# A change to a kernel

A Trainium2 kernel in Tile. Each change is traced through the code before it is run; then its result is given, and at the end why.

## The inputs

From the reference program:

~~~python
D_MODEL = 1024
BATCH = 1
SEQ = 512
DEPTH = 2
MIX_WIDTH = D_MODEL
PLE_DIM = 256
QBLOCK = 128
EPS = 1e-6
W_A = MIX_WIDTH // 4
POOL_WINDOWS = (2, 4, 8, 16)
N_POOL_GROUPS = 4
POOL_GC = W_A // N_POOL_GROUPS
W_B = MIX_WIDTH - W_A
DV_B = 128
H_B = W_B // DV_B
DK_B = DV_B // 2
B_ROT = DK_B // 4
ROPE_THETA = 500000.0
W_C = MIX_WIDTH // 2
DV_C = 128
H_C = W_C // DV_C
D_NOPE = 128
D_ROPE = 64
DQK_C = D_NOPE + D_ROPE
Q_LORA = 256
KV_LORA = 128
MLA_THETA = 10000.0
W_D = MIX_WIDTH - W_C
DK_D = 128
DV_D = 128
H_D = W_D // DV_D
CONV_K = 4
CHUNK = 64
CONV_CH = H_D * (2 * DK_D + DV_D)
EVEN_WIDTHS = (W_A, W_A, 2 * H_B * DK_B, 2 * H_B * DK_B, H_B * DV_B, W_B)
ODD_WIDTHS = (Q_LORA, KV_LORA, D_ROPE, W_C, CONV_CH, H_D, H_D, W_D)
N_MIXERS = 2
N_META = 16
BLOCK = 128
NEG_INF = -1e30
FOX_HEADS = 16
FOX_HEAD_DIM = D_MODEL // FOX_HEADS
FOX_IN = 3 * D_MODEL + FOX_HEADS
FOX_FORGET_BIAS = 2.0
HG_HEADS = 8
HG_KEY_DIM = 128
HG_VAL_DIM = D_MODEL // HG_HEADS
TOP_K = 2
def setup_inputs(seed=0):
    out = dict(first_inputs(seed))
    for name, value in second_inputs(seed + 1).items():
        if name != "x":
            out[name + "_2"] = value
    return out
def setup_inputs(seed=0):
    import zlib
    import numpy as np
    out = dict(_drawn_inputs(seed))
    spreads = {}
    factors = {'ev_pool_scale': 7.374,
     'ev_q_norm': 5.483,
     'ev_k_norm': 5.06,
     'ev_subln': 4.211,
     'od_q_a_norm': 8.0,
     'od_kv_a_norm': 8.0,
     'od_q_norm': 8.0,
     'od_k_norm': 8.0,
     'od_a_log': 2.766,
     'od_o_norm': 7.001,
     'meta_tokens_2': 3.446,
     'fox_norm_2': 6.846,
     'fox_b_f_2': 4.09,
     'fox_q_norm_2': 6.543,
     'fox_k_norm_2': 8.0,
     'hg_norm_2': 5.93,
     'hg_b_f_2': 29.049,
     'hg_lb_logits_2': 4.099,
     'hg_o_norm_2': 8.0,
     'moe_norm_2': 3.715,
     'moe_b_grp_2': 8.0,
     'moe_b_rt_2': 5.928}
    for name, (base, spread) in spreads.items():
        noise = np.random.default_rng([zlib.crc32(name.encode()), seed]).standard_normal(out[name].shape)
        drawn = base * np.exp(spread * noise) if base else spread * noise
        out[name] = jnp.asarray(drawn.astype(out[name].dtype))
    for name, factor in factors.items():
        out[name] = (out[name] * factor).astype(out[name].dtype)
    return out
~~~

## The kernel

This version passes the check below. Parts that the changes do not touch are left out, as marked.

~~~python
import math
from contextlib import ExitStack, contextmanager
import numpy as np
import concourse.bass as bass
import concourse.tile as tile
from concourse import mybir
from concourse._compat import with_exitstack
F32 = mybir.dt.float32
F32R = mybir.dt.float32r
BF = mybir.dt.bfloat16
I32 = mybir.dt.int32
AF = mybir.ActivationFunctionType
ALU = mybir.AluOpType
AX = mybir.AxisListType
PSUM = bass.MemoryType.PSUM
EPS = 1e-6
NEG = -1.0e30
P = 128
D = 1024
def bc(ap, shape):
    return ap.to_broadcast(shape)
class Kern:
    def __init__(self, ctx, tc, A, out):
        self.ctx, self.tc, self.nc, self.A, self.out = ctx, tc, tc.nc, A, out
# ... lines 25 to 31 stand in the diff
    def pool(self, name, bufs=1, **kw):
        return self.tc.tile_pool(name=name, bufs=bufs, reuse_waits="tile", **kw)
    def consts(self):
        nc, c = self.nc, self.const
        with self.pool("ctmp", 1) as t, self.pool("cps", 2, space=PSUM) as ps:
            io = t.tile([P, P], F32, name="io")
            nc.gpsimd.iota(io, pattern=[[1, P]], base=0, channel_multiplier=-1, allow_small_or_imprecise_dtypes=True)
            self.ident = c.tile([P, P], F32, name="ident")
            nc.vector.tensor_scalar(self.ident, io, 0.0, None, op0=ALU.is_equal)
            self.identb = c.tile([P, P], BF, name="identb")
            nc.vector.tensor_copy(self.identb, self.ident)
            self.maskU = c.tile([P, P], BF, name="maskU")
# ... lines 44 to 94 left out
        nc, A = self.nc, self.A
# ... lines 96 to 148 left out
    def rstd(self, pool, ss, n, name, eps=EPS):
# ... lines 150 to 155 left out
        for _ in range(3):
# ... lines 157 to 163 left out
    def split(self, hi, lo, src, hi_eng="act", lo_eng="pool"):
# ... lines 165 to 174 left out
        at = 0
# ... lines 176 to 181 left out
        per = min(nk, self.wcols // nw)
        sub = max(1, 1024 // nw)
        for k0 in range(0, nk, per):
# ... lines 185 to 196 left out
    def proj_tm(self, xh, xl, toks, W, n0, nw, evac, K=D, tile_outer=False):
        nc = self.nc
        nk = K // P
        def step(o, k, wh, wl, t0, tw):
            nc.tensor.matmul(o, xh[:, k, t0:t0 + tw], wh, start=(k == 0), stop=False)
            nc.tensor.matmul(o, xh[:, k, t0:t0 + tw], wl, start=False, stop=False)
            nc.tensor.matmul(o, xl[:, k, t0:t0 + tw], wh, start=False, stop=(k == nk - 1))
        if tile_outer:
            ws = list(self.w_stream(W, K, n0, nw))
            for i, (t0, tw) in enumerate(toks):
                ps = self.psmm.tile([P, 512], F32, name="mm")
                for k, wh, wl in ws:
                    step(ps[:tw, :nw], k, wh, wl, t0, tw)
                evac(i, ps[:tw, :nw])
            return
        ps = [self.psmm.tile([P, 512], F32, name="mm") for _ in toks]
        for k, wh, wl in self.w_stream(W, K, n0, nw):
            for i, (t0, tw) in enumerate(toks):
                step(ps[i][:tw, :nw], k, wh, wl, t0, tw)
        for i, (t0, tw) in enumerate(toks):
            evac(i, ps[i][:tw, :nw])
    def proj_fm(self, xh, xl, cuts, W, n0, nw, evac, K=D):
        nc = self.nc
        nk = K // P
        fs = [(f, min(P, nw - f)) for f in range(0, nw, P)]
        if not isinstance(cuts[0], list):
            cuts = [cuts] * len(fs)
        ps = [[self.psmm.tile([P, 512], F32, name="mm") for _ in cuts[a]] for a in range(len(fs))]
        for k, wh, wl in self.w_stream(W, K, n0, nw):
            for a, (f, fw) in enumerate(fs):
                for b, (t0, tw) in enumerate(cuts[a]):
                    o = ps[a][b][:fw, :tw]
                    nc.tensor.matmul(o, wh[:, f:f + fw], xh[:, k, t0:t0 + tw], start=(k == 0), stop=False)
                    nc.tensor.matmul(o, wh[:, f:f + fw], xl[:, k, t0:t0 + tw], start=False, stop=False)
                    nc.tensor.matmul(o, wl[:, f:f + fw], xh[:, k, t0:t0 + tw], start=False, stop=(k == nk - 1))
        for a, (f, fw) in enumerate(fs):
            for b, (t0, tw) in enumerate(cuts[a]):
                evac(a, b, ps[a][b][:fw, :tw])
    def to_fm(self, pool, src, nk, gain, xh, xl, tag, meta=None, kout=0, pst=None):
# ... lines 236 to 240 left out
            pt = pst.tile([P, 512], F32, name="tp")
# ... lines 242 to 246 left out
            pm = pst.tile([P, 512], F32, name="tp")
# ... lines 248 to 252 left out
    def evac_split(self, ps, hi, lo, g=None):
        nc = self.nc
        if g is None:
            nc.scalar.activation(hi, ps, AF.Copy)
            nc.vector.tensor_sub(lo, ps, hi.bitcast(F32))
        else:
            nc.scalar.activation(hi, ps, AF.Copy, scale=g)
            nc.vector.scalar_tensor_tensor(lo, ps, g, hi.bitcast(F32), op0=ALU.mult, op1=ALU.subtract)
    def norm_fm(self, pool, gname, xh, xl, tag, meta=False):
        nc = self.nc
        ss = pool.tile([P, 5], F32, name=tag + "ss")
# ... lines 264 to 345 left out
        cc, s2, half = self.rope[which]
# ... lines 347 to 353 left out
    def attn_scores_exp(self, pool, mms, n, tag, sums, bufs=3):
# ... lines 355 to 359 left out
        nm = pool.tile([P, 1], F32, name=tag + "nm", bufs=4)
# ... lines 361 to 365 left out
        nc, A, tc = self.nc, self.A, self.tc
        W = A["ev_w_in"][0]
        toks = [(i * P, P) for i in range(4)]
# ... lines 369 to 378 left out
            xh = xp.tile([P, 8, 512], F32R, name="xh")
            xl = xp.tile([P, 8, 512], F32R, name="xl")
# ... lines 381 to 401 left out
            og = sc.tile([P, 4, 6, 128], F32, name="og")
# ... lines 403 to 407 left out
                        def ev(i, ps):
                            if i % 2:
                                nc.scalar.activation(zf[:, i], ps, AF.Copy)
                            else:
                                nc.vector.tensor_copy(zf[:, i], ps)
                        self.proj_tm(xh, xl, toks, W, 512 + 768 * which + 384 * grp, 384, ev)
                        sq = wk.tile([P, 4, 6, 64], F32, name="sq", bufs=1)
                        ss = wk.tile([P, 4, 6], F32, name="ss")
# ... lines 416 to 426 left out
                            pt = self.pstp.tile([P, 512], F32, name="tp")
# ... lines 428 to 438 left out
                        def ev(i, ps):
                            if i % 2:
                                nc.scalar.activation(vt[i], ps, AF.Copy)
                            else:
                                nc.vector.tensor_copy(vt[i], ps)
# ... lines 444 to 449 left out
                            sm = wk.tile([P, 2], F32, name="sm", bufs=4)
# ... lines 451 to 462 left out
                            pt = self.pstp.tile([P, 512], F32, name="tp")
                            for j in range(i + 1):
                                nc.tensor.transpose(pt[:, j * P:(j + 1) * P], a[:, j * P:(j + 1) * P], self.ident)
                            aT = wk.tile([P, 512], F32, name="aT")
# ... lines 467 to 488 left out
                            t = wk.tile([P, 384], F32, name="gt", bufs=3)
# ... lines 490 to 537 left out
                    mh, ml = xp.tile([P, 8, 512], F32R, name="xh"), xp.tile([P, 8, 512], F32R, name="xl")
                    for a in range(2):
                        pa = self.psmm.tile([P, 512], F32, name="mm")
# ... lines 541 to 545 left out
                        pt = self.pstp.tile([P, 512], F32, name="tp")
# ... lines 547 to 561 left out
    def ple_proj(self, li, pool):
        nc, A = self.nc, self.A
        toks = [(i * P, P) for i in range(4)]
        pp = pool.tile([P, 4, D], F32, name="pp")
        wsp = getattr(self, "wsp", None)
        with self.pool("p_k", 1) as wk, self.pool("p_w", 2) as self.wsp:
# ... lines 568 to 575 left out
            for n0 in range(0, D, 512):
                def ev(i, ps):
                    nc.scalar.activation(pp[:, i, n0:n0 + 512], ps, AF.Copy, scale=0.5)
                self.proj_tm(pth, ptl, toks, A["ple_w_proj"][li], n0, 512, ev, K=256)
        self.wsp = wsp
        return pp
    def odd_layer(self):
        nc, A, tc = self.nc, self.A, self.tc
        W = A["od_w_in"][0]
        toks = [(i * P, P) for i in range(4)]
        alt = lambda i, dst, src: (nc.scalar.activation(dst, src, AF.Copy) if i % 2 else nc.vector.tensor_copy(dst, src))
        with ExitStack() as es:
            po = lambda name, bufs=1, **kw: es.enter_context(self.pool(name, bufs, **kw))
            sc = po("o_sc")
            keep = ExitStack()
# ... lines 591 to 597 stand in the diff
            xp = ro("o_x", 1, side="right")
            self.wsp = ro("o_wsp", 2, side="right")
            self.psmm = ro("o_mm", 4, space=PSUM)
            self.pstp = ro("o_tp", 2, space=PSUM)
            self.pss = ro("o_s", 1, space=PSUM)
            self.psn = ro("o_n1", 1, space=PSUM)
            xh = xp.tile([P, 8, 512], F32R, name="xh")
            xl = xp.tile([P, 8, 512], F32R, name="xl")
# ... lines 606 to 608 left out
            gn = sc.tile([P, 1], F32, name="o_gn")
# ... lines 610 to 623 left out
            cqh, cql = kp.tile([P, 2, 512], F32R, name="cqh"), kp.tile([P, 2, 512], F32R, name="cql")
            ckh, ckl = kp.tile([P, 1, 512], F32R, name="ckh"), kp.tile([P, 1, 512], F32R, name="ckl")
            self.lvl = self.level_masks(kp, 6, True, F32)
            kr = kp.tile([P, 4, 1, 64], F32, name="kr")
            ss1 = kp.tile([P, 4, 3], F32, name="ss1")
            with self.pool("o_p1", 2) as wk:
# ... lines 630 to 635 left out
                    sq = wk.tile([P, 512], F32, name="sq1")
# ... lines 637 to 652 left out
                    t = wk.tile([P, 512], F32, name="sq1")
# ... lines 654 to 656 left out
                    t = wk.tile([P, 512], F32, name="sq1")
                    nc.scalar.activation(t, ps, AF.Tanh, scale=0.5)
                    nc.vector.scalar_tensor_tensor(cg[a], t, 1.0, ps, op0=ALU.add, op1=ALU.mult)
                def conv(c):
                    def ev_c(a, b, ps):
                        f = 4 * c + a
                        x = wk.tile([P, 515], F32, name="cx", bufs=4)
                        nc.gpsimd.memset(x[:, 0:3], 0.0)
                        alt(1, x[:, 3:], ps)
                        y = (qT, kT, vT)[c][:, a]
                        nc.vector.tensor_scalar(y, x[:, 0:512], self.col("conv", f), None, op0=ALU.mult)
                        for j in range(1, 4):
                            nc.vector.scalar_tensor_tensor(y, x[:, j:j + 512], self.col("conv", 12 * j + f), y,
                                                           op0=ALU.mult, op1=ALU.add)
                        t = wk.tile([P, 512], F32, name="sq1")
                        self.silu2(y, t)
                    self.proj_fm(xh, xl, [(0, 512)], W, 960 + 512 * c, 512, ev_c)
# ... lines 674 to 689 stand in the diff
                nc.vector.tensor_scalar(n2[:, :, 1], n2[:, :, 1], 4.0 * EPS, None, op0=ALU.add)
                self.l2 = self.rstd(kp, n2, 1.0, "l2", eps=0.0)
            rs_.close()
            mx = ExitStack()
            mo = lambda name, bufs=1, **kw: mx.enter_context(self.pool(name, bufs, **kw))
            self.wraw, self.wcols, self.wsp = raw1, 768, wsp1
            self.psmm = self.pss = mo("o_mm1", 3, space=PSUM)
            self.stag = "mm"
            self.pstp = mo("o_tp1", 1, space=PSUM)
# ... lines 699 to 707 stand in the diff
            self.raw_pool(es, "o_raw2", 4)
            xp = po("o_x2", 1, side="right")
            self.wsp = po("o_wsp2", 4, side="right")
            self.psmm = po("o_mm2", 4, space=PSUM)
            self.pstp = po("o_tp2", 2, space=PSUM)
            pp = self.ple_proj(1, po("o_pp"))
            mh, ml = xp.tile([P, 8, 512], F32R, name="xh"), xp.tile([P, 8, 512], F32R, name="xl")
            for h in range(4):
                self.split(mh[:, h, :], ml[:, h, :], cg[h], lo_eng="dve")
            self.to_fm(sc, [od[:, i].rearrange("p a b -> p (a b)") for i in range(4)], 4, lambda k: on2, mh, ml, "of", kout=4)
# ... lines 718 to 724 stand in the diff
        qn = [wk.tile([P, 512], F32, name=f"qn{h}") for h in range(2)]
        kn = [wk.tile([P, 512], F32, name=f"kn{h}") for h in range(2)]
        qr = wk.tile([P, 512], F32, name="qr")
        krT = wk.tile([P, 512], F32, name="krT")
        vt = wk.tile([P, 4, 2, P], F32, name="vt", bufs=2)
        for which in range(2):
            w = (192, P)[which]
            z = wk.tile([P, 4, 2, 192], F32, name="zq", bufs=2)[:, :, :, 0:w]
            def ev(i, ps):
                if which == 0:
                    alt(i, z[:, i], ps.rearrange("p (a b) -> p a b", a=2))
                else:
                    pv = ps.rearrange("p (h a b) -> p h a b", h=2, a=2)
                    alt(i, z[:, i], pv[:, :, 0, :])
                    alt(i + 1, vt[:, i], pv[:, :, 1, :])
# ... lines 740 to 760 left out
            for a in range(3):
                pt = self.pstp.tile([P, 512], F32, name="tp")
                for i in range(4):
                    src = z[:, i, a, 0:P] if a < 2 else ro[:, i].rearrange("p a b -> p (a b)")
                    nc.tensor.transpose(pt[:, i * P:(i + 1) * P], src, self.ident)
                if which == 0 and a < 2:
# ... lines 767 to 772 stand in the diff
            for i in range(4):
                n = P * (i + 1)
                sm = wk.tile([P, 1], F32, name="sm", bufs=2)
# ... lines 776 to 781 left out
                pt = self.pstp.tile([P, 512], F32, name="tp")
                for j in range(i + 1):
                    nc.tensor.transpose(pt[:, j * P:(j + 1) * P], p[:, j * P:(j + 1) * P], self.ident)
                aT = wk.tile([P, 512], F32, name="aT", bufs=2)
# ... lines 786 to 794 left out
        T = lambda name: kp.tile([P, 4, 4], F32, name=name)
        W = lambda name: wk.tile([P, 4, 4], F32, name=name, bufs=1)
# ... lines 797 to 818 left out
    def delta(self, wk, qT, kT, vT, od, dg):
# ... lines 820 to 822 left out
        T = lambda name: wk.tile([P, 4, 4], F32, name=name)
# ... lines 824 to 829 left out
        S = wk.tile([P, 4, P], F32, name="S")
        nc.vector.memset(S, 0.0)
        mb = lambda m: bc(m[:, None, :], [P, 4, P])
# ... lines 833 to 845 stand in the diff
            for h in range(4):
                nc.scalar.activation(gt[:, h], gt[:, h], AF.Exp, bias=ngc[:, i, h:h + 1])
                nc.scalar.activation(L[:, h], L[:, h], AF.Exp, bias=gc[:, i, h:h + 1], scale=-1.0)
            nc.gpsimd.tensor_mul(qd, qT[:, :, sl], qd)
# ... lines 850 to 854 left out
            for h in range(4):
                nc.vector.scalar_tensor_tensor(L[:, h], pkk[:, h], b2[:, i, h:h + 1], L[:, h], op0=ALU.mult, op1=ALU.mult)
            nc.vector.tensor_mul(gt, pqk, gt)
            pk, pv = PS(), PS()
            for h in range(4):
# ... lines 860 to 866 stand in the diff
            nc.vector.tensor_mul(vb, pv, cb(hb))
            X, Z = B("X", 2), B("Z", 2)
            nc.vector.scalar_tensor_tensor(X, L, -1.0, mb(self.lvl[0]), op0=ALU.mult, op1=ALU.mult)
            nc.vector.tensor_add(X, X, mb(self.ident))
            pz = PS()
            for h in range(4):
# ... lines 873 to 879 stand in the diff
                    nc.tensor.matmul(py[:, h], M[:, h], Z[:, h], start=True, stop=True)
                Y = B("Y", 2)
                nc.scalar.activation(Y, py, AF.Copy)
# ... lines 883 to 885 left out
                if lv < 5:
# ... lines 887 to 889 left out
                    nc.vector.tensor_sub(X, X, px)
                nc.vector.tensor_sub(Z, Z, pd)
            pu, pw = PS(), PS()
            for h in range(4):
# ... lines 894 to 902 stand in the diff
                for h in range(4):
                    nc.tensor.matmul(pws[r, h], Wt[:, h, r], S[:, h], start=True, stop=True)
                vn = B("vn")
                nc.vector.tensor_sub(vn[r], U[r], pws[r])
                po_ = PS(self.psc)
# ... lines 908 to 916 left out
            sq = wk.tile([P, P], F32, name="osq")
            ss = wk.tile([P, 4], F32, name="oss")
            for h in range(4):
                nc.scalar.activation(sq, od[:, i, h], AF.Square, accum_out=ss[:, h:h + 1])
            nc.vector.tensor_mul(ss, ss, rq[:, i])
            nc.vector.tensor_mul(ss, ss, rq[:, i])
            r = self.rstd(wk, ss, 128, "or")
# ... lines 924 to 929 stand in the diff
        nc.vector.scalar_tensor_tensor(e, x, -1.0, x, op0=ALU.mult, op1=ALU.min)
        nc.scalar.activation(e, e, AF.Exp)
# ... lines 932 to 943 left out
    def fox_layer(self):
        nc, A, tc = self.nc, self.A, self.tc
        W = A["fox_w_in_2"][0]
# ... lines 947 to 963 stand in the diff
            nc.vector.scalar_tensor_tensor(gqk, self.col("fox_q_norm_2"), 0.125, self.col("fox_k_norm_2"),
                                           op0=ALU.mult, op1=ALU.mult)
            chl = sc.tile([P, T], F32R, name="chl")
            sel = sc.tile([P, 16], F32R, name="sel")
            mk16 = sc.tile([16, 16], F32, name="mk16")
            with self.pool("f_c", 1) as wk:
# ... lines 970 to 977 left out
                on = wk.tile([16, T], F32, name="on")
# ... lines 979 to 987 left out
                nc.vector.tensor_scalar(s1, io, -32.0, None, op0=ALU.is_equal)
                nc.vector.scalar_tensor_tensor(sel, io, 0.0, s1, op0=ALU.is_equal, op1=ALU.add)
# ... lines 990 to 1090 stand in the diff
        T = 528
        cuts = [(0, 264), (264, 264)]
        toks = [(16 + i * P, P) for i in range(4)] + [(0, 16)]
        with ExitStack() as es:
            po = lambda name, bufs=1, **kw: es.enter_context(self.pool(name, bufs, **kw))
# ... lines 1096 to 1104 left out
            xh = xp.tile([P, 8, T], F32R, name="xh")
            xl = xp.tile([P, 8, T], F32R, name="xl")
# ... lines 1107 to 1126 left out
            vm = sc.tile([16, D], F32, name="vm")
            ob = [sc.tile([P, 8, P], F32, name=f"ob{i}") for i in range(4)]
            for n0 in range(0, D, 512):
                def ev_v(i, ps):
                    nc.scalar.activation((vt[i] if i < 4 else vm)[:, n0:n0 + 512], ps, AF.Copy)
# ... lines 1132 to 1136 left out
                    def ev(a, b, ps):
                        if a == 0:
                            nc.scalar.activation(q, ps, AF.Silu)
                        else:
                            nc.scalar.activation(fb[:, 264 * b:264 * b + 264], ps, AF.Exp, bias=nbf[:, h:h + 1], scale=-1.0)
# ... lines 1142 to 1146 left out
                    sq = wk.tile([P, 8, P], F32, name="sq", bufs=1)
                    nc.gpsimd.tensor_mul(sq, ob[i], ob[i])
                    ss = wk.tile([P, 8], F32, name="ss")
# ... lines 1150 to 1162 left out
            mh, ml = xp.tile([P, 8, 512], F32R, name="xh"), xp.tile([P, 8, 512], F32R, name="xl")
            self.to_fm(sc, [o.rearrange("p a b -> p (a b)") for o in ob], 8, lambda k: self.col("hg_o_norm"), mh, ml, "gf")
            self.out_proj(mh, ml, A["hg_w_out_2"][0])
    def hg_head(self, wk, psa, h, q, fb, lb, lc, tiny, cont, vt, vm, ob):
        nc = self.nc
        T = 528
# ... lines 1169 to 1174 left out
        nc.scalar.activation(lf, fb, AF.Ln, bias=tiny)
# ... lines 1176 to 1181 left out
        at = 0
# ... lines 1183 to 1193 left out
        for lv in range(-1, 7):
            if lv < 0:
                lt, rt = kx, q
            else:
# ... lines 1198 to 1200 left out
                E = t5("E", 512)
# ... lines 1202 to 1218 left out
        pt = self.pstp.tile([P, 512], F32, name="tp")
# ... lines 1220 to 1225 left out
        S = t5("S", 512, bufs=1)
        pS = psa.tile([P, 512], F32, name="mm")
# ... lines 1228 to 1234 left out
        pO = self.psmm.tile([P, 512], F32, name="mm")
# ... lines 1236 to 1251 left out
        nc, A, tc = self.nc, self.A, self.tc
        meta = li == 0
# ... lines 1254 to 1256 left out
        T = 4 * P + (16 if meta else 0)
# ... lines 1258 to 1300 left out
                oh = wk.tile([P, 5, 256], F32R, name="oh", bufs=1)
# ... lines 1302 to 1334 left out
                    pt = pa.tile([P, 512], F32, name="pt")
# ... lines 1336 to 1386 left out
    def overflow(self, li, nt, hs, hh, hl, D1, D2, rws, cnt, nbi):
        nc, A, tc = self.nc, self.A, self.tc
        rows = [P] * 4 + [16]
        T = 4 * P + (16 if nt == 5 else 0)
# ... lines 1391 to 1394 left out
        with tc.If(nb > 0):
            with self.pool("v_k", 1) as wk, self.pool("v_p", 1, space=PSUM) as ps:
# ... lines 1397 to 1399 left out
                V, X = wk.tile([P, 32, 8], F32, name="V"), wk.tile([P, 32, 8], F32, name="X")
# ... lines 1401 to 1430 left out
                    oh = wk.tile([P, 5, 64], F32R, name="oh")
# ... lines 1432 to 1497 left out
    def route(self, wk, ps, li, nt, hs, hh, hl, D1, D2, G1, G2, rws, cnt, nbi):
        nc, A = self.nc, self.A
# ... lines 1500 to 1506 left out
        ss = wk.tile([P, 5], F32, name="ss")
# ... lines 1508 to 1523 left out
                pt = ps.tile([P, 512], F32, name="tp")
# ... lines 1525 to 1537 left out
        S = lambda n, k: wk.tile([P, 5, k], F32, name=n)
# ... lines 1539 to 1542 left out
        R = lambda n: wk.tile([P, 5], F32, name=n)
# ... lines 1544 to 1558 left out
        nc.vector.tensor_reduce(gs, ge, axis=AX.X, op=ALU.add)
# ... lines 1560 to 1588 left out
        before = wk.tile([P, P], F32, name="before")
        nc.gpsimd.iota(before, pattern=[[1, P]], base=0, channel_multiplier=-1, allow_small_or_imprecise_dtypes=True)
        nc.vector.tensor_scalar(before, before, 0.0, None, op0=ALU.is_gt)
        pr = ps.tile([P, 512], F32, name="tp")
# ... lines 1593 to 1615 left out
        nc.vector.tensor_reduce(nbf, F, axis=AX.XY, op=ALU.add)
        nc.vector.tensor_copy(nbi, nbf)
        for x, v in enumerate((D1, D2, G1, G2)):
            pr = ps.tile([P, 512], F32, name="tp")
            for i in range(4):
                nc.tensor.matmul(pr[:, i * P:(i + 1) * P], bc(v[:, i:i + 1], [P, P]), self.ident, start=True, stop=True)
            nc.scalar.activation(rws[:, x, 0:512], pr, AF.Copy)
            if nt == 5:
# ... lines 1624 to 1630 stand in the diff
        for n0 in range(0, D, 512):
# ... lines 1632 to 1638 stand in the diff
        hh, hl = xp.tile([P, 8, 512], F32R, name="xh"), xp.tile([P, 8, 512], F32R, name="xl")
        self.to_fm(wk, self.h, 8, None, hh, hl, "ph")
        for n0 in range(0, D, 512):
            def ev(i, ps):
                t = wk.tile([P, 512], F32, name="sg", bufs=4)
                h = self.h[i][:, n0:n0 + 512]
                nc.scalar.activation(t, ps, AF.Tanh, scale=0.5)
                nc.vector.scalar_tensor_tensor(t, t, 1.0, pp[:, i, n0:n0 + 512], op0=ALU.add, op1=ALU.mult)
                nc.vector.tensor_add(h, h, t)
            self.proj_tm(hh, hl, toks, A["ple_w_gate"][li], n0, 512, ev, tile_outer=(n0 > 0))
    def program(self):
# ... lines 1650 to 1663 stand in the diff
@with_exitstack
def tile_kernel(ctx: ExitStack, tc: tile.TileContext, A, out):
    Kern(ctx, tc, A, out).program()
# ... lines 1667 to 1675 left out
def kernel(**inputs):
# ... lines 1677 to 1688 left out
    for i, (shape, dtype) in enumerate(_OUTS):
        dt = _mybir.dt.from_np(_np.dtype(dtype))
        outs.append(nc.dram_tensor(f"out_{i}_dram", shape, dt, kind="ExternalOutput").ap())
# ... lines 1692 to 1695 left out
~~~

## The check

Each version is built for the chip and then run in the instruction-level simulator with its race detector on. The run must end, and the outputs must be finite and agree with the reference within bounds. A version can fail by a data race, a semaphore race, a deadlock, NaN or inf, wrong values, a read of memory that it has not written, or a refusal by the build. The simulator fills memory that was never written with NaN and refuses most reads of bytes that still belong to an earlier tile. Tile gives a tile its slot at its first write; tiles of one tag take their slots in the order in which the code first writes them, while other ready work may be reordered; a deadlock over slots is found when the kernel is built. The race detector takes semaphore waits and drains, with what follows from them, as order. Queue order serves between TensorE's matmuls and transposes, except in the row-tile case below; on another engine it does not order a compute instruction's write after an earlier compute instruction's read, whatever the distance. It also counts as data races, when nothing orders them, two engines on one PSUM bank and 32-partition quadrant, reads included; two matmuls from different row tiles of one tiling mode into one bank and quadrant; and two Pool instructions in which different Q7 cores both read or both write the same 16 partitions, the cores being counted from each operand's start partition. A wait on an engine's compute instruction covers its earlier compute instructions. Most reads of SBUF or PSUM bytes last written under another tensor's name are refused, padding included.

## Change 1, to the kernel above

~~~diff
--- before.py
+++ after.py
@@ -25,7 +25,6 @@
         self.const = ctx.enter_context(self.pool("const", 1))
         self.hp = ctx.enter_context(self.pool("hp", 1))
         self.h = [self.hp.tile([P, D], F32, name=f"h{i}") for i in range(4)]
-        self.hm = self.hp.tile([16, D], F32, name="hm")
         self.uid = 0
     def raw_pool(self, es, name, bufs, cols=2048):
         self.wraw, self.wcols = es.enter_context(self.pool(name, bufs, side="right")), cols
@@ -591,7 +590,7 @@
             kp = keep.enter_context(self.pool("o_keep", 1))
             rs_ = ExitStack()
             ro = lambda name, bufs=1, **kw: rs_.enter_context(self.pool(name, bufs, **kw))
-            self.raw_pool(keep, "o_raw1", 2, 768)
+            self.raw_pool(keep, "o_raw1", 1, 768)
             raw1 = self.wraw
             wsp1 = keep.enter_context(self.pool("o_wsp1", 1, side="right"))
             self.raw_pool(rs_, "o_raw", 3)
@@ -674,16 +673,18 @@
                 conv(0)
                 conv(1)
                 self.proj_tm(xh, xl, toks, W, 2504, 512, ev_dg)
-                conv(2)
-                self.proj_fm(xh, xl, [(0, 512)], W, 448, 512, ev_cg)
                 pn = self.psn.tile([P, 512], F32, name="n")
-                for c in range(2):
+                def sumsq(c):
                     for a in range(4):
-                        t = wk.tile([P, 512], F32, name="sq1")
-                        nc.scalar.activation(t, (qT, kT)[c][:, a], AF.Square)
+                        t = wk.tile([P, 515], F32, name="cx", bufs=4)
+                        nc.scalar.activation(t[:, 0:512], (qT, kT)[c][:, a], AF.Square)
                         for i in range(4):
                             j = (i * 2 + c) * 4 + a
                             nc.tensor.matmul(pn[:, j:j + 1], t[:, i * P:(i + 1) * P], self.ones[:, 0:1], start=True, stop=True)
+                sumsq(0)
+                conv(2)
+                sumsq(1)
+                self.proj_fm(xh, xl, [(0, 512)], W, 448, 512, ev_cg)
                 n2 = wk.tile([P, 4, 2, 4], F32, name="n2", bufs=1)
                 nc.vector.tensor_copy(n2.rearrange("p i c h -> p (i c h)"), pn[:, :32])
                 nc.vector.tensor_scalar(n2[:, :, 0], n2[:, :, 0], 128.0, 512.0 * EPS, op0=ALU.mult, op1=ALU.add)
@@ -699,9 +700,11 @@
             self.psd = mo("o_d1", 2, space=PSUM)
             self.psc = mo("o_c1", 2, space=PSUM)
             ml_, dl = mo("o_mla", 1), mo("o_dl", 1)
-            self.mla_pair(ml_, 0, cqh, cql, ckh, ckl, kr, ss1, gn, gq, cg)
+            mprep = lambda g: self.mla_prep(ml_, g, cqh, cql, ckh, ckl, kr, ss1, gn, gq)
+            m0 = mprep(0)
             self.delta(dl, qT, kT, vT, od, dg)
-            self.mla_pair(ml_, 1, cqh, cql, ckh, ckl, kr, ss1, gn, gq, cg)
+            self.mla_attend(ml_, 0, cg, *m0)
+            self.mla_attend(ml_, 1, cg, *mprep(1))
             mx.close()
             keep.close()
             self.stag = "s"
@@ -718,7 +721,7 @@
             self.out_proj(mh, ml, A["od_w_out"][0])
             with self.pool("o_ple", 1) as wk:
                 self.ple(1, xp, wk, pp)
-    def mla_pair(self, wk, g, cqh, cql, ckh, ckl, kr, ss1, gn, gq, cg):
+    def mla_prep(self, wk, g, cqh, cql, ckh, ckl, kr, ss1, gn, gq):
         nc, A = self.nc, self.A
         toks = [(i * P, P) for i in range(4)]
         alt = lambda i, dst, src: (nc.scalar.activation(dst, src, AF.Copy) if i % 2 else nc.vector.tensor_copy(dst, src))
@@ -767,6 +770,9 @@
                     nc.vector.tensor_scalar(qn[a], pt, gn, None, op0=ALU.mult)
                 else:
                     nc.scalar.activation(((qn + [qr]), (kn + [krT]))[which][a], pt, AF.Copy)
+        return qn, qr, kn, krT, vt
+    def mla_attend(self, wk, g, cg, qn, qr, kn, krT, vt):
+        nc = self.nc
         for a in range(2):
             b = 64 * a
             po_ = self.psmm.tile([P, 512], F32, name="mm")
@@ -833,13 +839,13 @@
         def PS(pool=None):
             t = (pool or self.psd).tile([P, 512], F32, name="c" if pool is self.psc else "d")
             return t.rearrange("p (h c) -> p h c", h=4)
-        for i in range(4):
+        B = lambda name, bufs=1: wk.tile([P, 4, P], F32, name=name, bufs=bufs)
+        def prep(i):
             sl = slice(i * P, (i + 1) * P)
-            B = lambda name, bufs=1: wk.tile([P, 4, P], F32, name=name, bufs=bufs)
             pgr = PS()
             for h in range(4):
                 nc.tensor.matmul(pgr[:, h], bc(g[:, i, h:h + 1], [P, P]), self.trib, start=True, stop=True)
-            gt, L, qd = B("gt", 2), B("L", 2), B("qd", 2)
+            gt, L, qd = B("gt", 3), B("L", 2), B("qd", 3)
             nc.vector.tensor_add(gt, pgr, mb(self.madd))
             nc.vector.tensor_add(L, pgr, mb(self.mstr))
             nc.scalar.activation(qd, pgr, AF.Exp)
@@ -860,7 +866,7 @@
                 nc.tensor.transpose(pk[:, h], kT[:, h, sl], self.ident)
             for h in range(4):
                 nc.tensor.transpose(pv[:, h], vT[:, h, sl], self.ident)
-            kbe, kdec, vb = B("kbe"), B("kdec", 2), B("vb")
+            kbe, kdec, vb = B("kbe"), B("kdec", 3), B("vb")
             cb = lambda t: bc(t[:, i, :, None], [P, 4, P])
             nc.vector.tensor_mul(kbe, pk, cb(be))
             nc.vector.tensor_mul(kdec, pk, cb(kd))
@@ -873,7 +879,7 @@
                 nc.tensor.transpose(pz[:, h], X[:, h], self.ident)
             nc.scalar.activation(Z, pz, AF.Copy)
             for lv in range(1, 6):
-                M = B("M", 2)
+                M = B("M")
                 (nc.vector if lv == 1 else nc.gpsimd).tensor_mul(M, L, mb(self.lvl[lv]))
                 py = PS()
                 for h in range(4):
@@ -894,9 +900,11 @@
                 nc.tensor.matmul(pu[:, h], Z[:, h], vb[:, h], start=True, stop=True)
             for h in range(4):
                 nc.tensor.matmul(pw[:, h], kbe[:, h], Z[:, h], start=True, stop=True)
-            U, Wt = B("U", 2), B("Wt", 2)
+            U, Wt = B("U", 3), B("Wt", 3)
             nc.scalar.activation(U, pu, AF.Copy)
             nc.scalar.activation(Wt, pw, AF.Copy)
+            return U, Wt, qd, gt, kdec
+        def chain(i, U, Wt, qd, gt, kdec):
             for c in range(2):
                 r = slice(64 * c, 64 * c + 64)
                 pws = PS(self.psc)
@@ -924,6 +932,11 @@
             nc.vector.tensor_mul(r, r, rq[:, i])
             nc.vector.tensor_mul(od[:, i], od[:, i], bc(r[:, :, None], [P, 4, P]))
             nc.gpsimd.tensor_mul(od[:, i], od[:, i], dg[:, i])
+        pre = [prep(0)]
+        for i in range(4):
+            if i < 3:
+                pre.append(prep(i + 1))
+            chain(i, *pre[i])
     def softplus(self, wk, out, x, shp, tag):
         nc = self.nc
         e, u, d = (wk.tile(shp, F32, name=tag + n) for n in "eud")
@@ -947,17 +960,22 @@
         T = 528
         cuts = [(0, 264), (264, 264)]
         toks = [(16 + i * P, P) for i in range(4)] + [(0, 16)]
+        alt = lambda i, dst, src: (nc.scalar.activation(dst, src, AF.Copy) if i % 2 else nc.vector.tensor_copy(dst, src))
         with ExitStack() as es:
             po = lambda name, bufs=1, **kw: es.enter_context(self.pool(name, bufs, **kw))
-            self.raw_pool(es, "f_raw", 4)
+            self.raw_pool(es, "f_raw", 2)
             xp = po("f_x", 1, side="right")
-            self.wsp = po("f_wsp", 2, side="right")
+            self.wsp = po("f_wsp", 4, side="right")
             sc = po("f_sc")
-            self.psmm = po("f_mm", 5, space=PSUM)
+            self.psmm = po("f_mm", 3, space=PSUM)
             self.pstp = po("f_tp", 1, space=PSUM)
-            self.pss = po("f_s", 2, space=PSUM)
+            self.pss = po("f_s", 3, space=PSUM)
+            pso = po("f_po", 1, space=PSUM)
+            nc.scalar.preload_act_table_set("natural_log_exp_and_others")
             xh = xp.tile([P, 8, T], F32R, name="xh")
             xl = xp.tile([P, 8, T], F32R, name="xl")
+            mh = sc.tile([P, 8, T], F32R, name="mh")
+            ml = sc.tile([P, 8, T], F32R, name="ml")
             with self.pool("f_n", 1) as npool:
                 self.norm_fm(npool, "fox_norm", xh, xl, "f", meta=True)
             gqk = sc.tile([P, 1], F32, name="gqk")
@@ -990,101 +1008,135 @@
                 nc.vector.tensor_scalar(mk16, io[:16], 0.0, NEG, op0=ALU.is_gt, op1=ALU.mult)
             vt = [sc.tile([P, D], F32, name=f"v{i}") for i in range(4)]
             vm = sc.tile([16, D], F32, name="vm")
-            for n0 in range(0, D, 512):
-                def ev_v(i, ps):
-                    nc.scalar.activation((vt[i] if i < 4 else vm)[:, n0:n0 + 512], ps, AF.Copy)
-                self.proj_tm(xh, xl, toks, W, 2048 + n0, 512, ev_v)
-            oh = po("f_o", 1)
-            mh = oh.tile([P, 8, T], F32R, name="mh")
-            ml = oh.tile([P, 8, T], F32R, name="ml")
-            with self.pool("f_wk", 2) as wk:
-                for c in range(8):
-                    qk = {}
-                    def ev_q(a, b, ps):
-                        if b == 0:
-                            qk[a] = wk.tile([P, T], F32, name="qk"[a] + "T", bufs=2)
-                        d = qk[a][:, 264 * b:264 * b + 264]
-                        nc.scalar.activation(d, ps, AF.Copy)
-                        sq = wk.tile([P, 264], F32, name="sq", bufs=2)
-                        nc.gpsimd.tensor_mul(sq, d, d)
-                        pq = self.pss.tile([P, 512], F32, name="s")[:, :264]
+            qm, km = sc.tile([P, 8, 16], F32, name="qm"), sc.tile([P, 8, 16], F32, name="km")
+            wk = po("f_wk", 2)
+            def qk_pair(c):
+                out = []
+                for a in range(2):
+                    d = wk.tile([P, T], F32, name="qk"[a] + "T", bufs=2)
+                    def ev(_, b, ps):
+                        x = d[:, 264 * b:264 * b + 264]
+                        sq = wk.tile([P, 264], F32, name="sq")
+                        nc.scalar.activation(sq, ps, AF.Square)
+                        nc.vector.tensor_copy(x, ps)
+                        pq = self.psmm.tile([P, 512], F32, name="mm")[:, :264]
                         nc.tensor.matmul(pq, self.blk, sq, start=True, stop=True)
                         nc.scalar.activation(sq, pq, AF.Ln, bias=self.epsc, scale=1.0 / 64)
                         nc.scalar.activation(sq, sq, AF.Exp, scale=-0.5)
                         if a == 0:
-                            nc.vector.scalar_tensor_tensor(d, d, gqk, sq, op0=ALU.mult, op1=ALU.mult)
+                            nc.vector.scalar_tensor_tensor(x, x, gqk, sq, op0=ALU.mult, op1=ALU.mult)
                         else:
-                            nc.gpsimd.tensor_mul(d, d, sq)
-                    self.proj_fm(xh, xl, cuts, W, [(P * c, P), (D + P * c, P)], 256, ev_q)
-                    self.fox_pair(wk, c, qk[0], qk[1], vt, vm, chl, sel, mk16, mh, ml)
-            self.out_proj(mh, ml, A["fox_w_out_2"][0], meta=True)
-    def fox_pair(self, wk, c, qT, kT, vt, vm, chl, sel, mk16, mh, ml):
-        nc = self.nc
-        po_ = self.psmm.tile([P, 512], F32, name="mm")
-        pom = self.psmm.tile([P, 512], F32, name="mm")
-        for a in range(2):
-            h = 2 * c + a
+                            nc.gpsimd.tensor_mul(x, x, sq)
+                        if b == 0:
+                            nc.gpsimd.tensor_copy((qm, km)[a][:, c], x[:, 0:16])
+                    self.proj_fm(xh, xl, cuts, W, a * D + P * c, P, ev)
+                    out.append(d)
+                return out
+            def v_proj():
+                for n0 in range(0, D, 512):
+                    def ev_v(i, ps):
+                        alt(i, (vt[i] if i < 4 else vm)[:, n0:n0 + 512], ps)
+                    self.proj_tm(xh, xl, toks, W, 2048 + n0, 512, ev_v, tile_outer=True)
+            def attend(c, qT, kT):
+                pot = pso.tile([P, 512], F32, name="o").rearrange("p (a i d) -> p a i d", a=2, i=4)
+                su = wk.tile([P, 2, 4], F32, name="su")
+                for i in range(4):
+                    n = 16 + P * (i + 1)
+                    k0 = 0 if i < 3 else 16
+                    w = n - k0
+                    ss = [self.pss.tile([P, 512], F32, name="s") for _ in range(2)]
+                    sl = [bc(sel[:, 2 * c + a:2 * c + a + 1], [P, P]) for a in range(2)]
+                    qs = [qT[64 * a:64 * a + 64, 16 + i * P:16 + i * P + P] for a in range(2)]
+                    for a in range(2):
+                        nc.tensor.matmul(ss[a][:, :w], qs[a], kT[64 * a:64 * a + 64, k0:n], start=True, stop=False)
+                    for a in range(2):
+                        nc.tensor.matmul(ss[a][:, :w], sl[a], chl[:, k0:n], start=False, stop=False)
+                        nc.tensor.matmul(ss[a][:, w - P:w], self.identb, self.maskU, start=False, stop=True)
+                    if k0:
+                        sm = self.pss.tile([P, 512], F32, name="s")
+                        for a in range(2):
+                            o = sm[:, 16 * a:16 * a + 16]
+                            nc.tensor.matmul(o, qs[a], kT[64 * a:64 * a + 64, 0:16], start=True, stop=False)
+                            nc.tensor.matmul(o, sl[a], chl[:, 0:16], start=False, stop=True)
+                    nm = wk.tile([P, 2, 2], F32, name="nm", bufs=3)
+                    for a in range(2):
+                        nc.vector.tensor_reduce(nm[:, 0, a:a + 1], ss[a][:, :w], axis=AX.X, op=ALU.max, negate=True)
+                    if k0:
+                        nc.vector.tensor_reduce(nm[:, 1], sm[:, 0:32].rearrange("p (a k) -> p a k", a=2), axis=AX.X,
+                                                op=ALU.max, negate=True)
+                        nc.vector.tensor_tensor(nm[:, 0], nm[:, 0], nm[:, 1], op=ALU.min)
+                        s2 = wk.tile([P, 2], F32, name="s2")
+                    for a in range(2):
+                        h = 2 * c + a
+                        vs = slice(64 * h, 64 * h + 64)
+                        p = wk.tile([P, T], F32, name="p", bufs=3)
+                        nc.scalar.activation(p[:, k0:n], ss[a][:, :w], AF.Exp, bias=nm[:, 0, a:a + 1], accum_out=su[:, a, i:i + 1])
+                        if k0:
+                            nc.scalar.activation(p[:, 0:16], sm[:, 16 * a:16 * a + 16], AF.Exp, bias=nm[:, 0, a:a + 1],
+                                                 accum_out=s2[:, a:a + 1])
+                        pt = self.pstp.tile([P, 512], F32, name="tp")
+                        for j in range(i + 1):
+                            nc.tensor.transpose(pt[:, j * P:(j + 1) * P], p[:, 16 + j * P:16 + (j + 1) * P], self.ident)
+                        tm = sm[:16, 256 + P * a:256 + P * a + P] if k0 else pt[:16, (i + 1) * P:(i + 2) * P]
+                        nc.tensor.transpose(tm, p[:, 0:16], self.ident)
+                        aT = wk.tile([P, 512], F32, name="aT", bufs=3)
+                        aTm = wk.tile([16, P], F32, name="aTm", bufs=3)
+                        alt(1, aT[:, :P * (i + 1)], pt[:, :P * (i + 1)])
+                        alt(0, aTm, tm)
+                        nc.tensor.matmul(pot[:, a, i], aTm, vm[:, vs], start=True, stop=False)
+                        for j in range(i + 1):
+                            nc.tensor.matmul(pot[:, a, i], aT[:, j * P:(j + 1) * P], vt[j][:, vs], start=False, stop=(j == i))
+                    if k0:
+                        nc.vector.tensor_add(su[:, :, 3], su[:, :, 3], s2)
+                nc.vector.reciprocal(su, su)
+                og = wk.tile([P, 4, 2, 64], F32, name="og")
+                nc.vector.tensor_mul(og.rearrange("p i a d -> p a i d"), pot, bc(su[:, :, :, None], [P, 2, 4, 64]))
+                return og
+            def gather(c, og):
+                pt = self.pstp.tile([P, 512], F32, name="tp")
+                for i in range(4):
+                    nc.tensor.transpose(pt[:, i * P:(i + 1) * P], og[:, i].rearrange("p a d -> p (a d)"), self.ident)
+                self.evac_split(pt, mh[:, c, 16:], ml[:, c, 16:])
+            cur = qk_pair(0)
+            v_proj()
+            for c in range(8):
+                og = attend(c, *cur)
+                if c < 7:
+                    cur = qk_pair(c + 1)
+                gather(c, og)
+            self.fox_meta(wk, qm, km, vm, chl, sel, mk16, mh, ml)
+            self.out_proj(mh, ml, A["fox_w_out_2"][0], meta=True, tile_outer=True)
+    def fox_meta(self, wk, qm, km, vm, chl, sel, mk16, mh, ml):
+        nc = self.nc
+        s = self.pss.tile([P, 512], F32, name="s")
+        for h in range(16):
+            c, a = divmod(h, 2)
             r = slice(64 * a, 64 * a + 64)
-            vs = slice(64 * h, 64 * h + 64)
-            sl = bc(sel[:, h:h + 1], [P, P])
-            ptm = self.psmm.tile([P, 512], F32, name="mm")
-            aTs = []
-            s = self.pss.tile([P, 512], F32, name="s")[:16, :16]
-            nc.tensor.matmul(s, qT[r, 0:16], kT[r, 0:16], start=True, stop=False)
-            nc.tensor.matmul(s, sl[:, :16], chl[:, 0:16], start=False, stop=True)
-            sm = wk.tile([16, 16], F32, name="sm16")
-            nc.vector.tensor_add(sm, s, mk16)
-            nm = wk.tile([16, 1], F32, name="nm16")
-            nc.vector.tensor_reduce(nm, sm, axis=AX.X, op=ALU.max, negate=True)
-            su = wk.tile([16, 1], F32, name="su16")
-            nc.scalar.activation(sm, sm, AF.Exp, bias=nm, accum_out=su)
-            nc.vector.reciprocal(su, su)
-            nc.vector.tensor_scalar(sm, sm, su, None, op0=ALU.mult)
-            pt = self.pstp.tile([P, 512], F32, name="tp")
-            nc.tensor.transpose(pt[:16, :16], sm, self.ident[:16, :16])
-            smT = wk.tile([16, 16], F32, name="sm16T")
-            nc.vector.tensor_copy(smT, pt[:16, :16])
-            nc.tensor.matmul(pom[r, 0:16], vm[:, vs], smT, start=True, stop=True)
-            for i in range(4):
-                n = 16 + P * (i + 1)
-                pieces = [(0, n)] if n <= 512 else [(0, 264), (264, n - 264)]
-                p = wk.tile([P, 528], F32, name="p", bufs=3)
-                nm = wk.tile([P, 2], F32, name="nm", bufs=4)
-                su = wk.tile([P, 2], F32, name="su", bufs=4)
-                ss = []
-                for j, (s0, sw) in enumerate(pieces):
-                    s = self.pss.tile([P, 512], F32, name="s")
-                    last = j == len(pieces) - 1
-                    nc.tensor.matmul(s[:, :sw], qT[r, 16 + i * P:16 + i * P + P], kT[r, s0:s0 + sw], start=True, stop=False)
-                    nc.tensor.matmul(s[:, :sw], sl, chl[:, s0:s0 + sw], start=False, stop=not last)
-                    if last:
-                        nc.tensor.matmul(s[:, sw - P:sw], self.identb, self.maskU, start=False, stop=True)
-                    nc.vector.tensor_reduce(nm[:, j:j + 1], s[:, :sw], axis=AX.X, op=ALU.max, negate=True)
-                    ss.append(s)
-                if len(pieces) == 2:
-                    nc.vector.tensor_tensor(nm[:, 0:1], nm[:, 0:1], nm[:, 1:2], op=ALU.min)
-                for j, (s0, sw) in enumerate(pieces):
-                    nc.scalar.activation(p[:, s0:s0 + sw], ss[j][:, :sw], AF.Exp, bias=nm[:, 0:1], accum_out=su[:, j:j + 1])
-                if len(pieces) == 2:
-                    nc.vector.tensor_add(su[:, 0:1], su[:, 0:1], su[:, 1:2])
-                nc.vector.reciprocal(su[:, 0:1], su[:, 0:1])
-                nc.vector.tensor_scalar(p[:, :n], p[:, :n], su[:, 0:1], None, op0=ALU.mult)
-                nc.tensor.transpose(ptm[:16, i * P:(i + 1) * P], p[:, 0:16], self.ident)
-                pt = self.pstp.tile([P, 512], F32, name="tp")
-                for j in range(i + 1):
-                    nc.tensor.transpose(pt[:, j * P:(j + 1) * P], p[:, 16 + j * P:16 + (j + 1) * P], self.ident)
-                aT = wk.tile([P, 512], F32, name="aT", bufs=4)
-                nc.scalar.activation(aT[:, :P * (i + 1)], pt[:, :P * (i + 1)], AF.Copy)
-                aTs.append(aT)
-            aTm = wk.tile([16, 512], F32, name="aTm", bufs=2)
-            nc.vector.tensor_copy(aTm, ptm[:16])
-            for i in range(4):
-                o = po_[r, i * P:(i + 1) * P]
-                nc.tensor.matmul(o, vm[:, vs], aTm[:, i * P:(i + 1) * P], start=True, stop=False)
-                for j in range(i + 1):
-                    nc.tensor.matmul(o, vt[j][:, vs], aTs[i][:, j * P:(j + 1) * P], start=False, stop=(j == i))
-        self.evac_split(po_, mh[:, c, 16:], ml[:, c, 16:])
-        self.evac_split(pom[:, 0:16], mh[:, c, 0:16], ml[:, c, 0:16])
+            o = s[:16, 16 * h:16 * h + 16]
+            nc.tensor.matmul(o, qm[r, c], km[r, c], start=True, stop=False)
+            nc.tensor.matmul(o, bc(sel[:, h:h + 1], [P, 16]), chl[:, 0:16], start=False, stop=True)
+        sv = s[:16, 0:256].rearrange("p (h k) -> p h k", h=16)
+        p = wk.tile([16, 16, 16], F32, name="mp", bufs=1)
+        nc.vector.tensor_add(p, sv, bc(mk16[:, None, :], [16, 16, 16]))
+        mx, su = wk.tile([16, 16], F32, name="mmx", bufs=1), wk.tile([16, 16], F32, name="msu", bufs=1)
+        nc.vector.tensor_reduce(mx, p, axis=AX.X, op=ALU.max)
+        nc.vector.tensor_sub(p, p, bc(mx[:, :, None], [16, 16, 16]))
+        nc.scalar.activation(p, p, AF.Exp)
+        nc.vector.tensor_reduce(su, p, axis=AX.X, op=ALU.add)
+        nc.vector.reciprocal(su, su)
+        nc.vector.tensor_mul(p, p, bc(su[:, :, None], [16, 16, 16]))
+        pt = self.pss.tile([P, 512], F32, name="s")
+        for h in range(16):
+            nc.tensor.transpose(pt[:16, 16 * h:16 * h + 16], p[:, h], self.ident[:16, :16])
+        pT = wk.tile([16, 256], F32, name="mpT", bufs=1)
+        nc.vector.tensor_copy(pT, pt[:16, 0:256])
+        pom = self.pss.tile([P, 512], F32, name="s")
+        for h in range(16):
+            c, a = divmod(h, 2)
+            nc.tensor.matmul(pom[64 * a:64 * a + 64, 16 * c:16 * c + 16], vm[:, 64 * h:64 * h + 64], pT[:, 16 * h:16 * h + 16],
+                             start=True, stop=True)
+        pv = pom[:, 0:128].rearrange("p (c q) -> p c q", c=8)
+        self.evac_split(pv, mh[:, :, 0:16], ml[:, :, 0:16])
     def hgrn_layer(self):
         nc, A, tc = self.nc, self.A, self.tc
         W = A["hg_w_in_2"][0]
@@ -1624,7 +1676,7 @@
                 pr = ps.tile([P, 512], F32, name="pl")
                 nc.tensor.matmul(pr[:, 0:16], bc(v[:16, 4:5], [16, P]), self.ident[:16, :16], start=True, stop=True)
                 nc.vector.tensor_copy(rws[:, x, 512:528], pr[:, 0:16])
-    def out_proj(self, mh, ml, W, meta=False):
+    def out_proj(self, mh, ml, W, meta=False, tile_outer=False):
         nc = self.nc
         off = 16 if meta else 0
         toks = [(off + i * P, P) for i in range(4)] + ([(0, 16)] if meta else [])
@@ -1632,7 +1684,7 @@
             def ev(i, ps):
                 h = self.h[i][:, n0:n0 + 512] if i < 4 else self.hm[:, n0:n0 + 512]
                 nc.vector.tensor_add(h, h, ps)
-            self.proj_tm(mh, ml, toks, W, n0, 512, ev)
+            self.proj_tm(mh, ml, toks, W, n0, 512, ev, tile_outer=tile_outer)
     def ple(self, li, xp, wk, pp):
         nc, A = self.nc, self.A
         toks = [(i * P, P) for i in range(4)]
@@ -1650,14 +1702,16 @@
         nc, A = self.nc, self.A
         for i in range(4):
             nc.sync.dma_start(self.h[i], A["x"][0, i * P:(i + 1) * P, :])
-        nc.sync.dma_start(self.hm, A["meta_tokens_2"])
         self.consts()
         self.rope_tables()
         self.even_layer()
         self.odd_layer()
-        self.fox_layer()
-        self.moe_layer(0)
-        self.hgrn_layer()
+        with self.pool("meta") as mp:
+            self.hm = mp.tile([16, D], F32, name="hm")
+            nc.sync.dma_start(self.hm, A["meta_tokens_2"])
+            self.fox_layer()
+            self.moe_layer(0)
+            self.hgrn_layer()
         self.moe_layer(1)
         for i in range(4):
             nc.sync.dma_start(self.out[0, i * P:(i + 1) * P, :], self.h[i])
~~~

### Trace

1. Hunks, in order.
- `__init__`: `hm` leaves pool `hp`.
- `o_raw1`: 2 slots become 1.
- `sumsq(c)`: squares use tag `cx`, `pn` columns are unchanged, and the calls interleave with `conv(2)`.
- `mla_pair` splits into `mla_prep` and `mla_attend`, with `delta` between them.
- `delta` splits into `prep` and `chain`: `gt`, `qd`, `kdec`, `U`, `Wt` get 3 slots, `M` gets 1, and `prep` runs one chunk ahead.
- `fox_layer` pools: `f_raw` 2, `f_wsp` 4. PSUM `f_mm` 3, `f_tp` 1, `f_s` 3, `f_po` 1. A table preload is added; `mh`/`ml` move to `sc`.
- New `qk_pair`, `v_proj`, `attend`, `gather`, `fox_meta`; new tiles `qm`, `km`.
- `out_proj` gains `tile_outer`.
- `program`: `hm` lives in pool `meta` around three layers.

2. `sumsq`. Does `pn` get all 32 columns? `j = (i*2+c)*4+a` runs from 0 (i=c=a=0) to 31 (i=3, c=1, a=3), each once. Every matmul has `start=True, stop=True`, so clearing bits harms no sum. The Trainium skill (PSUM — Partial Sum Buffer) states that a first matmul clears bits, not data. `t[:, 0:512]` is written and only `t[:, i*P:(i+1)*P]` is read. `qT` and `kT` come from `conv(0)` and `conv(1)`, both earlier. Each `cx` tile is released after its four matmuls, which need no later `cx` tile.

3. MLA split. `qn0`, `qn1`, `kn0`, `kn1`, `qr`, `krT` have one slot and stay live across `delta`, which allocates from `dl`, `psd` and `psc`. `mprep(1)` is evaluated after `mla_attend(ml_, 0, ...)` is traced, so its writes wait only on earlier readers. The middle of both functions is left out.

4. `delta` pipeline. Order: prep0, prep1, chain0, prep2, chain1, prep3, chain2, chain3. The carried tags need at most two live tiles and have three slots. `M` with one slot is written at level lv and read by `matmul(py[:, h], M[:, h], ...)` before level lv+1 allocates. Lines 883 to 885 and 887 to 889 are left out. `S` is updated only in `chain`, in order of i.

5. Fox PSUM: 3+1+3+1 = 8 banks, the whole of PSUM, as with 5+1+2 before.

6. `qk_pair` slots in `f_mm`. `proj_fm` with `nw = P` and two cuts takes two `mm` tiles. `ev` for b=0 takes `pq` as the third. For b=1 its `pq` takes the slot of `ps[0][0]`, whose readers (Square, copy) are already traced, so three slots suffice. ScalarE and VectorE both read `ps`; Tile serializes two engines on one tile's bank. `proj_fm` was called with a list for `n0` before and an integer now, the form `conv` uses.

7. `tile_outer` in `v_proj` and `out_proj`. `per = min(8, 2048 // 512) = 4`, so the raw stream holds 2 chunks for 2 `f_raw` slots. `sub = 1024 // 512 = 2` suggests 4 split tiles live at once, matching `f_wsp` 4. The tile lines of `w_stream` are left out.

8. `attend` widths. i=0: n=144, w=144. i=2: n=400. i=3: n=528, k0=16, w=512. The transpose bank: for i=2 `tm = pt[:16, 384:512]` fits; for i=3 `tm` goes to `sm[:16, 256:384]` or `[384:512]`. At i=3 `ss[0]`, `ss[1]` and `sm` fill the three `s` slots, and the previous pair was released by its Exp calls.

9. The paired score matmuls: `qs[0]` starts at partition 0, `qs[1]` at 64, each 64 rows, so these are different row tiles of one mode. They write `ss[0]` and `ss[1]`, two live tiles and therefore two banks. That closes it.

10. The `sm` tile at i=3, first met at c=0. The matmuls are:
- a=0: `matmul(sm[:, 0:16], qs[0], kT[0:64, 0:16], start=True)`, a 64-row tile at row 0.
- a=0: `matmul(sm[:, 0:16], sl[0], chl[:, 0:16])`, 128 rows.
- a=1: `matmul(sm[:, 16:32], qs[1], kT[64:128, 0:16], start=True)`, a 64-row tile at row 64.
- a=1: the 128-row matmul with `sl[1]`.

Is accumulation safe? Group 0 stops before group 1 starts, so the second clear harms nothing. Is the bank access ordered? The first and third matmuls come from row tiles 0 and 64 of the 64-row mode, and both write bank `sm` on all four quadrants. The Trainium skill (PSUM — Partial Sum Buffer) states that different row tiles may not access one bank at the same time and that software must synchronize them; disjoint columns do not help.

What orders them? Between two TensorE instructions Tile gives queue order only. The third matmul's operands: `qs[1]`, `kT` and `sl[1]` were already awaited for the `ss[1]` matmuls. No other engine reads `sm` until the `tensor_reduce` after both groups. No semaphore wait lies between the two; only a 128-row matmul does, and the check excludes queue order across row tiles. In the old code each head took a fresh tile, `s = self.pss.tile(...)`, so that separation went with the removed block. This is a bank conflict that no wait orders.

11. `fox_meta`. All sixteen heads share `s`. h=0 reads `qm[0:64, 0]`, h=1 reads `qm[64:128, 0]`, and so on to h=15 at rows 64 to 127. All write `s[:16, 16h:16h+16]`, one bank, quadrant 0. Row tiles alternate with no reader in between: the conflict of step 10, repeated. `qm` and `km` are fully written by `tensor_copy((qm, km)[a][:, c], x[:, 0:16])` for c=0 to 7. The transposes and the `pom` matmuls all start at row 0; `pom` differs by column tile, which is allowed.

12. `pot`. Its groups (a, i) run one after another, each with `start=True` first, from row 0. `aTm` [16,128] against `vm[:, vs]` [16,64] gives [128,64]. `su[:, a, i]` is filled for all 8 entries, `s2` is added at i=3, and normalisation comes afterwards. `tm` into `sm` follows the Exp read of `sm` under Tile's bank tracking. `gather` yields partitions (a d), tokens along columns, matching `mh[:, c, 16:]`.

13. `hm` is loaded by DMA on entry to `meta`. `moe_layer(1)` has `meta` false and falls outside; its reads are left out. The SBUF total for `delta` and `fox_layer` cannot be formed from the printed lines.

14. Weighing. Slot counts close in steps 3 to 8, and values close in steps 2 and 12. A refusal for space stays open through unseen lines only. The printed lines show unordered writes from row tiles 0 and 64 into one bank, first in `sm` at c=0, i=3, then in `fox_meta`, on every schedule. The forecast is that the race detector stops the run there.

Verdict before the run: it fails with a data race (chance of passing: 24 in 100).

### Result

The version failed with a data race.

~~~text
PsumBankConflict: PSUM bank conflict (core 0): PE WRITE(s_8029) and the earlier PE WRITE(s_8029) both use PSUM bank 5, partitions 0-31, and nothing orders them: the earlier instruction is PE instruction #4073 and engine PE is only synchronized with PE instructions through #4062. PSUM collision: two Tensor Engine matmuls from different row tiles (stationary operands at SBUF partitions 0 and 64, tiling mode 64x128) write the same PSUM bank quadrant (partitions 0-127 and 0-127) without ordering. The PE array runs different row tiles of one tiling mode concurrently; on trn2 this is NRT error 1004 (PSUM_COLLISION) at 4 or more fp32 columns per matmul and silently wrong sums at 1-2 columns.
Prior Instruction I-8030 :  PE Matmult wait:S[Activation_49]>=621 out=[dt.float32@s_8029_set:[[512, 128], [1, 16]]] in=[dt.float32@kT_7534_set:[[528, 64], [1, 16]], dt.float32@qT_7460_set+400:[[528, 64], [1, 128]]] start_tensor_calc=True stop_tensor_calc=False tile_size=(64, 128) tile_position=(0, 0) 
Current Instruction I-8032 :  PE Matmult out=[dt.float32@s_8029_set+16:[[512, 128], [1, 16]]] in=[dt.float32@kT_7534_set+33792:[[528, 64], [1, 16]], dt.float32@qT_7460_set+34192:[[528, 64], [1, 128]]] start_tensor_calc=True stop_tensor_calc=False tile_size=(64, 128) tile_position=(64, 0) 
~~~

## Trying a fix

Step 10 found this fault: I-8030 and I-8032 are its first and third matmuls, writing `s_8029` columns 0 to 15 and 16 to 31 in bank 5 from row tiles 0 and 64 of mode 64x128, with PE synchronized only through #4062 against #4073. Step 11 names the repeat in `fox_meta`. A zero-padded `km` makes both places full-row; PSUM has no spare bank.

~~~diff
--- before.py
+++ after.py
@@ -1009,5 +1009,6 @@
             vt = [sc.tile([P, D], F32, name=f"v{i}") for i in range(4)]
             vm = sc.tile([16, D], F32, name="vm")
-            qm, km = sc.tile([P, 8, 16], F32, name="qm"), sc.tile([P, 8, 16], F32, name="km")
+            qm, km = sc.tile([P, 8, 16], F32, name="qm"), sc.tile([P, 8, 2, 16], F32, name="km")
+            nc.vector.memset(km, 0.0)
             wk = po("f_wk", 2)
             def qk_pair(c):
@@ -1028,6 +1029,10 @@
                         else:
                             nc.gpsimd.tensor_mul(x, x, sq)
-                        if b == 0:
-                            nc.gpsimd.tensor_copy((qm, km)[a][:, c], x[:, 0:16])
+                        if b == 0 and a == 0:
+                            nc.gpsimd.tensor_copy(qm[:, c], x[:, 0:16])
+                        elif b == 0:
+                            for e in range(2):
+                                r = slice(64 * e, 64 * e + 64)
+                                nc.vector.tensor_copy(km[r, c, e], x[r, 0:16])
                     self.proj_fm(xh, xl, cuts, W, a * D + P * c, P, ev)
                     out.append(d)
@@ -1057,5 +1062,5 @@
                         for a in range(2):
                             o = sm[:, 16 * a:16 * a + 16]
-                            nc.tensor.matmul(o, qs[a], kT[64 * a:64 * a + 64, 0:16], start=True, stop=False)
+                            nc.tensor.matmul(o, qT[:, 16 + i * P:16 + i * P + P], km[:, c, a], start=True, stop=False)
                             nc.tensor.matmul(o, sl[a], chl[:, 0:16], start=False, stop=True)
                     nm = wk.tile([P, 2, 2], F32, name="nm", bufs=3)
@@ -1112,7 +1117,6 @@
         for h in range(16):
             c, a = divmod(h, 2)
-            r = slice(64 * a, 64 * a + 64)
             o = s[:16, 16 * h:16 * h + 16]
-            nc.tensor.matmul(o, qm[r, c], km[r, c], start=True, stop=False)
+            nc.tensor.matmul(o, qm[:, c], km[:, c, a], start=True, stop=False)
             nc.tensor.matmul(o, bc(sel[:, h:h + 1], [P, 16]), chl[:, 0:16], start=False, stop=True)
         sv = s[:16, 0:256].rearrange("p (h k) -> p h k", h=16)
~~~

Every matmul into `sm` and into the score tile of `fox_meta` now contracts all 128 rows, so no two row tiles meet in those banks. The zeroed half of `km` adds nothing to a head's sum. The half copies run on VectorE, which keeps Pool's cores off shifted start partitions. `km` grows by 512 bytes per partition in `sc`, and the SBUF total is not printed; a fault later in the run may also have been hidden. Passing is likelier than not. Chance of passing: 77 in 100.

The patched version passed the check.

The pass confirms that both places accumulate correctly from full-row matmuls against the zero-padded `km`, and that the larger `km` fits; the patched version was not run on a chip. It cures the fault, since no 64-row write into `sm` or the score tile of `fox_meta` remains. It gives up the half-row form of those matmuls and the Pool copy of the keys, which VectorE now makes. No run tested the `fox_meta` hunk alone.

## Why change 1 failed

The deciding rule stands in the message and in the Trainium skill (PSUM — Partial Sum Buffer): software must keep different row tiles from accessing one bank at the same time. Before the change each head's scores went to a fresh `s` tile, which kept the row tiles apart. The 64-row matmuls into `ss[a]` stay, protected by two live tiles in two banks.

The message reports error 1004 on trn2 at 4 or more fp32 columns; these write 16. Whether the 128-row matmul between them separates them on a chip was not tested.

The trace in hindsight. Step 10 decided it: the pair that it picked out is the pair in the message. One detail of step 10 is false: it lists `sl[1]` among the third matmul's operands, but `sl[1]` belongs to the fourth, and the message shows only `kT` and `qT` as inputs of I-8032. The conclusion does not depend on it. Steps 3, 4, 7 and 13 rested on left-out lines; step 7's four live split tiles were a guess from `sub`. The build succeeded, which settles the space doubt of steps 13 and 14 and rules out a deadlock over the slots counted in steps 3 to 8. Step 11's second conflict was not reached in the failing run; the patched version rewrites those matmuls. The value checks of steps 2 and 12 are supported only by the patched version, which keeps those lines.

To carry over. When a change packs several heads' matmul outputs into one PSUM tile, list each matmul's operand start partition and row count. Two matmuls of one tiling mode from different row tiles must not write one bank and 32-partition quadrant without a wait or an explicit drain between them; disjoint columns do not order them. Zero-padding one operand to all 128 rows removes the row tiles instead, provided that the other operand is finite in the added rows.
